# A change to a kernel

A Trainium2 kernel in Tile. Each change is traced through the code before it is run; then its result is given, and at the end why.

## The inputs

From the reference program:

~~~python
D_MODEL = 2048
BATCH = 1
SEQ = 512
DEPTH = 1
N_HEADS = 16
QK_NOPE_DIM = 128
QK_ROPE_DIM = 64
QK_HEAD_DIM = QK_NOPE_DIM + QK_ROPE_DIM
V_HEAD_DIM = 128
Q_LORA_RANK = 512
KV_LORA_RANK = 512
ROPE_THETA = 10000.0
Q_BLOCK = 128
POOL_WINDOWS = (2, 4, 8, 16)
POOL_GROUPS = 4
POOL_GROUP_DIM = D_MODEL // 8
POOL_WIDTH = POOL_GROUPS * POOL_GROUP_DIM
N_BRANCHES = 2
D_FF = (8 * D_MODEL + 3 * 256 - 1) // (3 * 256) * 256
EPS = 1e-6
IN_SPLITS = (Q_LORA_RANK, KV_LORA_RANK, QK_ROPE_DIM, POOL_WIDTH, N_BRANCHES * D_MODEL)
D_IN = sum(IN_SPLITS)
kernel_name = "hybrid_pool_mla_gated_block"
_drawn_inputs = setup_inputs
def setup_inputs(seed: int = 0) -> dict:
    key = jax.random.key(seed)
    ks = jax.random.split(key, 24)
    def w(k, shape, fan_in):
        return jax.random.normal(k, shape, jnp.float32) * fan_in ** -0.5
    def gain(k, shape):
        return 1.0 + 0.02 * jax.random.normal(k, shape, jnp.float32)
    L = DEPTH
    return {
        "x": jax.random.normal(ks[0], (BATCH, SEQ, D_MODEL), jnp.float32),
        "positions": jnp.broadcast_to(jnp.arange(SEQ, dtype=jnp.int32), (BATCH, SEQ)),
        "attn_norm_g": gain(ks[1], (L, D_MODEL)),
        "w_in": w(ks[2], (L, D_MODEL, D_IN), D_MODEL),
        "b_gate": 0.02 * jax.random.normal(ks[3], (L, N_BRANCHES * D_MODEL), jnp.float32),
        "q_a_norm_g": gain(ks[4], (L, Q_LORA_RANK)),
        "w_q_b": w(ks[5], (L, Q_LORA_RANK, N_HEADS * QK_HEAD_DIM), Q_LORA_RANK),
        "kv_a_norm_g": gain(ks[6], (L, KV_LORA_RANK)),
        "w_kv_b": w(ks[7], (L, KV_LORA_RANK, N_HEADS * (QK_NOPE_DIM + V_HEAD_DIM)), KV_LORA_RANK),
        "q_norm_g": gain(ks[8], (L, QK_HEAD_DIM)),
        "k_norm_g": gain(ks[9], (L, QK_HEAD_DIM)),
        "w_attn_o": w(ks[10], (L, N_HEADS * V_HEAD_DIM, D_MODEL), N_HEADS * V_HEAD_DIM),
        "w_pool_grp": w(ks[11], (L, POOL_GROUPS, POOL_GROUP_DIM, POOL_GROUP_DIM), POOL_GROUP_DIM),
        "pool_scale": gain(ks[12], (L, POOL_GROUPS, POOL_GROUP_DIM)),
        "w_pool_o": w(ks[13], (L, POOL_WIDTH, D_MODEL), POOL_WIDTH),
        "w_out": w(ks[14], (L, D_MODEL, D_MODEL), D_MODEL),
        "ffn_norm_g": gain(ks[15], (L, D_MODEL)),
        "w_ffn_gate": w(ks[16], (L, D_MODEL, D_FF), D_MODEL),
        "w_ffn_up": w(ks[17], (L, D_MODEL, D_FF), D_MODEL),
        "w_ffn_down": w(ks[18], (L, D_FF, D_MODEL), D_FF),
    }
def setup_inputs(seed=0):
    import zlib
    import numpy as np
    out = dict(_drawn_inputs(seed))
    spreads = {}
    factors = {'attn_norm_g': 5.137,
     'b_gate': 8.0,
     'q_a_norm_g': 23.265,
     'kv_a_norm_g': 23.655,
     'q_norm_g': 21.419,
     'k_norm_g': 22.076,
     'pool_scale': 16.274,
     'ffn_norm_g': 14.948}
    for name, (base, spread) in spreads.items():
        noise = np.random.default_rng([zlib.crc32(name.encode()), seed]).standard_normal(out[name].shape)
        drawn = base * np.exp(spread * noise) if base else spread * noise
        out[name] = __import__('jax').numpy.asarray(drawn.astype(out[name].dtype))
    for name, factor in factors.items():
        out[name] = (out[name] * factor).astype(out[name].dtype)
    return out
~~~

## The kernel

This version passes the check below. Parts that the changes do not touch are left out, as marked.

~~~python
import math
from contextlib import ExitStack
import concourse.bass as bass
import concourse.tile as tile
from concourse import mybir
from concourse._compat import with_exitstack
F32 = mybir.dt.float32
F32R = mybir.dt.float32r
I32 = mybir.dt.int32
AF = mybir.ActivationFunctionType
ALU = mybir.AluOpType
AX = mybir.AxisListType
S = 512
NT = S // 128
D = 2048
KT = D // 128
# ... lines 17 to 19 left out
FT = D_FF // 128
# ... lines 21 to 27 left out
RAW_BUFS, WSP_BUFS = 3, 5
WS_BUFS = 4
WARM = 8
FILLS = (2, 1, 2, 1, 2, 1, 1, 6)
class Unit:
    def __init__(self, ap, n, piece):
        self.ap, self.n = ap, n
        self.pieces = [Piece(self, o, piece) for o in range(0, n, piece)]
        self.ready = False
class Piece:
    def __init__(self, unit, off, n):
        self.unit, self.off, self.n = unit, off, n
        self.first, self.last = None, -1
        self.beside = False
# ... lines 42 to 45 left out
class Step:
    def __init__(self, run, i):
        self.run, self.first, self.last, self.unit = run, i, -1, None
class Program:
    def __init__(self):
        self.items, self.pieces, self.before, self.after = [], [], {}, {}
    def item(self, run, pieces=(), post=(), pre=()):
        i = len(self.items)
        self.items.append(run)
        for p in pieces:
            if not isinstance(p, Piece):
                self.pieces.append(Step(p, i))
                continue
            if p.first is None:
                p.first = i
                self.pieces.append(p)
            p.last = i
        for d, f in post:
            self.after.setdefault(i + d, []).append(f)
        for d, f in pre:
            self.before.setdefault(max(0, i - d), []).append(f)
    def emit(self, load, split, start):
        units = list(dict.fromkeys(p.unit for p in self.pieces if p.unit))
        place = {u: n for n, u in enumerate(units)}
        nu = npc = cur = 0
        def load_next():
            nonlocal nu
            load(units[nu])
            nu += 1
        start(load_next)
        for i, run in enumerate(self.items):
            for f in self.before.get(i, ()):
                f()
            while npc < len(self.pieces):
                p = self.pieces[npc]
                if p.unit:
                    cur = place[p.unit]
                while nu < len(units) and nu < cur + RAW_BUFS:
                    load_next()
                if p.first > i and sum(q.last >= i for q in self.pieces[max(0, npc - 64):npc]) >= WSP_BUFS:
                    break
                split(p) if p.unit else p.run()
                npc += 1
            run()
            for f in self.after.get(i, ()):
                f()
        for i in sorted(k for k in self.after if k >= len(self.items)):
            for f in self.after[i]:
                f()
@with_exitstack
def hybrid_block(ctx, tc, xT, pos, wcq, wckv, wkr, wu, wgp0, wgp, wga, wga3, wgrp, wpo, wq, wkv, wao, wo,
# ... lines 97 to 99 left out
    ctx.enter_context(tc.manual_schedule(engines={mybir.EngineType.PE}))
    const = ctx.enter_context(tc.tile_pool(name="const", bufs=1))
    slots = ctx.enter_context(tc.tile_pool(name="slots", bufs=36))
    dram = ctx.enter_context(tc.tile_pool(name="dram", bufs=1, space=bass.MemoryType.DRAM))
    psum = ctx.enter_context(tc.tile_pool(name="psum", bufs=2, space=bass.MemoryType.PSUM))
    phase = ExitStack()
    keep_ctx = ExitStack()
    keep = keep_ctx.enter_context(tc.tile_pool(name="keep", bufs=1))
    stage = phase.enter_context(tc.tile_pool(name="stage", bufs=1))
    work = phase.enter_context(tc.tile_pool(name="work", bufs=1))
    SETS = ("aacc", "bbcd")
    BANKS = {"a": 2, "b": 2, "c": 3, "d": 1}
    def slot(dt=F32, name="s"):
        return slots.tile([128, 2, 512], dt, name=name, tag="s")
    def ps(tag):
        return psum.tile([128, 512], F32, name="ps" + tag, tag=tag, bufs=BANKS[tag])
# ... lines 116 to 124 stand in the diff
            ntag[0] += 1
            tag = f"k{ntag[0]}"
        return const.tile(shape, F32, name=tag, tag=tag, bufs=bufs)
    def split(hi, lo, src, scale=None):
        if scale is None:
            act.copy(out=hi, in_=src)
            dve.tensor_tensor(out=lo, in0=src, in1=hi.bitcast(F32), op=ALU.subtract)
        else:
            act.activation(out=hi, in_=src, func=AF.Copy, scale=scale)
            dve.scalar_tensor_tensor(out=lo, in0=src, scalar=scale, in1=hi.bitcast(F32),
                                     op0=ALU.mult, op1=ALU.subtract)
    def load_unit(u):
        if u.ready:
            return
        u.raw = stage.tile([128, 1024], F32, name="raw", tag="raw", bufs=RAW_BUFS)
        r = u.raw[:, :u.n]
        nc.sync.dma_start(r, u.ap.rearrange("p a n -> p (a n)"))
    def split_piece(p):
        if p.unit.ready:
            return
        p.t = stage.tile([128, 2, 512], F32R, name="wsp", tag="wsp", bufs=WSP_BUFS)
        raw = p.unit.raw[:, p.off:p.off + p.n]
        if p.beside:
            v = p.t.rearrange("p a (n d) -> p (a n) d", d=128)
            split(v[:, :, 0:64], v[:, :, 64:128], raw.rearrange("p (n d) -> p n d", d=64))
        else:
            split(p.t[:, 0, :p.n], p.t[:, 1, :p.n], raw)
# ... lines 152 to 154 left out
    prog = Program()
    def gemm(units, rhs, tags, post, pre=(), hooks=None, nm=4, last=False, ahead=None, tail=None):
# ... lines 157 to 161 left out
        def step(ks, ms):
            def run():
                if ks[0] == 0 and not acc:
                    acc.extend(ps(t) for t in tags[:nm])
# ... lines 166 to 172 left out
        for k in range(nk - tail):
            if hooks and k in hooks:
                hooks[k]()
            prog.item(step([k], range(nm)), ([lambda k=k: ahead(k)] if ahead else []) + [pieces[k]], (), pre(k) if callable(pre) else pre if k == 0 else ())
        ks = list(range(nk - tail, nk))
        lead = pre(nk - 1) if callable(pre) else ()
        if last:
            for m in range(nm):
                prog.item(step(ks, [m]), [pieces[k] for k in ks], [(0, lambda m=m: post(acc, m))], lead)
        else:
            prog.item(step(ks, range(nm)), ([lambda: ahead(nk - 1)] if ahead else []) + [pieces[k] for k in ks],
                      [(0, lambda: [post(acc, m) for m in range(nm)])], lead)
    def column(units, rhs, tag, post, pre=()):
# ... lines 186 to 189 left out
        def step(j):
            def run():
                if j == 0:
                    acc.append(ps(tag))
# ... lines 194 to 201 left out
        return [lambda j=j: prog.item(step(j), [pieces[j]], [(0, lambda: post(acc[0]))] if j == n - 1 else (),
# ... lines 203 to 210 left out
    posi = const.tile([128, NT], I32, name="posi")
# ... lines 212 to 219 left out
    def rsqrt(o, in_):
        pool.tensor_tensor(out=o, in0=in_, in1=mhalf[:, :o.free_size()], op=ALU.pow)
    def token_sums(o, acc, tag):
        box = []
        def run():
            box.append(ps(tag))
            for t in range(NT):
                pe.matmul(box[0][:, 2 * t:2 * t + 2], acc[:, t * 128:(t + 1) * 128], ones[:, 0:2],
                          start=True, stop=True)
        def post():
            dve.tensor_copy(o, box[0][:, 0:2 * NT].rearrange("p (t two) -> p t two", two=2)[:, :, 0])
        return run, post
    def token_bc(o, v, tag, make=None):
        dg = [None]
        def prepare():
            dg[0] = make() if make else tmp()
            for t in range(NT):
                dve.tensor_scalar(out=dg[0][:, t * 128:(t + 1) * 128], in0=ident, scalar1=v[:, t:t + 1],
                                  scalar2=None, op0=ALU.mult)
        def run():
            p = ps(tag)
            pe.matmul(p, ones, dg[0], start=True, stop=True)
            dve.tensor_copy(o, p)
        return prepare, run
    def mean_square(s, n):
        dve.tensor_scalar(out=s, in0=s, scalar1=1.0 / n, scalar2=EPS, op0=ALU.mult, op1=ALU.add)
    def square_sum(acc, src, first):
        if first:
            act.activation(out=acc, in_=src, func=AF.Square)
        else:
            sq = tmp()
            act.activation(out=sq, in_=src, func=AF.Square)
            dve.tensor_tensor(out=acc, in0=acc, in1=sq, op=ALU.add)
    HK = KT // 2
    LO, HI = slice(0, 256), slice(256, 512)
    class Run:
        def __init__(self):
            self.loads, self.steps, self.extra = [], [], {}
        def macro(self, m):
            n = len(self.loads)
            self.loads.extend((m, x) for x in LOADS)
            for i in m.order:
                self.steps.append((m, i, n + NEED[i]))
        def plain(self, m):
            for u in range(m.nu):
                self.loads.append((m, u))
                self.steps.append((m, u, len(self.loads)))
        def spread(self, first, count, work):
            for n, f in enumerate(work):
                self.extra.setdefault(first + n * count // len(work), []).append(f)
        def load_to(self, n):
            while self.nload < min(len(self.loads), n):
                m, x = self.loads[self.nload]
                m.load(x)
                self.nload += 1
# ... lines 275 to 281 stand in the diff
                    nprep += 1
                m.product(i)
                late, deferred[:] = deferred[:], []
                m.post(i)
                for f in self.extra.get(n, []) + late:
                    f()
            for f in deferred:
                f()
            deferred.clear()
    T = {}
    class Operands:
        def __init__(self, key, j, top, bot, temp, skip=()):
            self.skip = skip
            self.T, self.j, self.t, self.b, self.temp = T.setdefault(key, {}), j, top, bot, temp
        def difference(self):
            self.d = self.temp("d")
            dve.tensor_tensor(out=self.d[:, :, LO], in0=self.t[:, :, HI], in1=self.t[:, :, LO], op=ALU.subtract)
        def sums(self):
            t, b, d = self.t, self.b, self.d
            dve.tensor_tensor(out=d[:, :, HI], in0=b[:, :, HI], in1=d[:, :, LO], op=ALU.subtract)
            dve.tensor_tensor(out=d[:, :, LO], in0=t[:, :, HI], in1=b[:, :, HI], op=ALU.subtract)
            dve.tensor_tensor(out=b[:, :, LO], in0=b[:, :, LO], in1=d[:, :, HI], op=ALU.subtract)
        def part(self, i):
            x, c = {1: (self.t, LO), 5: (self.d, LO), 2: (self.b, LO),
                    6: (self.d, HI), 7: (self.d, LO), 3: (self.b, HI), 4: (self.b, LO)}[i]
            r = slot(F32R, "T")
            split(r[:, :, LO], r[:, :, HI], x[:, :, c])
            self.T[i, self.j] = r
        def steps(self):
            return [self.difference] + [lambda i=i: self.part(i) for i in (1, 5, 2) if i not in self.skip] + [self.sums] + \
# ... lines 312 to 325 stand in the diff
    acts = {}
    def load_acts(dst, f):
        pool.dma_start(dst, F_d[f])
    def load_act(f):
        r = acts[f] = slot(F32R, "ff")
        load_acts(r[:, 1, :].bitcast(F32), f)
    def split_act(f):
        r = acts[f]
        split(r[:, 0, :], r[:, 1, :], r[:, 1, :].bitcast(F32))
    deferred = []
    class Macro:
# ... lines 337 to 343 stand in the diff
                return self.blocks(b, a).rearrange("p a n -> p (a n)")
            first, second = {"s1": ((2, 1), (2, 2)), "s3": ((1, 1), (2, 1))}.get(name) or ((int(name[0]), int(name[1])), None)
            nc.sync.dma_start(r, part(*first))
            if second:
                pool.dma_start(r, part(*second), accum_op=ALU.add)
            self.raw[name] = r
        def prepare(self, i):
            raw = self.raw
            if i == 6:
                dve.tensor_tensor(out=raw["11"], in0=raw["s1"], in1=raw["11"], op=ALU.add)
            elif i == 3:
                dve.tensor_tensor(out=raw["12"], in0=raw["12"], in1=raw["11"], op=ALU.add)
            src = raw[{1: "11", 6: "11", 2: "12", 7: "s3", 5: "s1", 4: "22", 3: "12"}[i]]
            self.s[i] = split_unit(src, i in self.early)
        def operand(self, i, k):
            return T[self.key][i, k // 2][:, k % 2, :].rearrange("p (a n) -> p a n", a=2)
        def product(self, i):
            first = i in (1, 5)
            if first:
                self.ps[i] = ps("a" if i == 1 else "d")
            o = self.ps[{2: 1, 7: 6, 4: 6}.get(i, i)]
# ... lines 365 to 372 left out
        def fold(self, o, bank):
            u = fast[0].tile([128, 256], F32, name="u", tag="u", bufs=2)
            act.copy(out=u, in_=bank[:, HI])
            dve.tensor_tensor(out=o, in0=bank[:, LO], in1=u, op=ALU.add)
        def post(self, i):
            if i == 1:
                self.ps[6] = ps("b")
                act.activation(out=self.ps[6], in_=self.ps[1], func=AF.Copy, scale=-1.0)
            elif i == 5:
                self.p5 = fast[0].tile([128, 512], F32, name="p5", tag="p5", bufs=1)
                act.copy(out=self.p5, in_=self.ps[5])
            elif i == 6:
                self.ps[3] = ps("c")
                act.activation(out=self.ps[3], in_=self.ps[6], func=AF.Copy, scale=-1.0)
# ... lines 387 to 398 stand in the diff
            self.done(i, self.gu if i in (2, 3, 4) else None)
    fast = [None]
    def wide(name):
        return fast[0].tile([128, 2, 512], F32, name=name, tag="w", bufs=1)
    def split_unit(src, early=False):
        if early:
            h, l = (slot(F32R, "ws0").rearrange("p a n -> p (a n)") for _ in range(2))
        else:
            r = fast[0].tile([128, 2, 1024], F32R, name="ws", tag="ws", bufs=depth[0])
# ... lines 408 to 410 left out
    class Gates(Macro):
        def __init__(self, half, w, m, m0):
            super().__init__("h", lambda b, a: w[m + b - 1, a - 1])
            self.half, self.m, self.m0 = half, m, m + m0
        def operand(self, i, k):
            if i <= 3:
                return hT[k + (HK if i > 1 else 0)][:, :, HI if i == 3 else LO]
            return super().operand(i, k)
        def done(self, i, g):
            for a in {3: (0,), 4: (1,)}.get(i, ()):
                m = self.m0 + a
                dve.tensor_tensor(out=g[:, a, :], in0=g[:, a, :], in1=inv_bc, op=ALU.mult)
                def last(a=a, m=m):
                    act.activation(out=g[:, a, :], in_=g[:, a, :], func=AF.Sigmoid, bias=vcol(V_BG + 16 * self.half + m))
                    nc.sync.dma_start(G_d[self.half][m], g[:, a, :])
                deferred.append(last)
    class GateUp(Macro):
        def __init__(self, f):
            super().__init__("x", lambda b, a: (wg, wup)[b - 1][f, a - 1], f == 0, (1, 5) if f == 0 else (), ("12", "s3") if f == 0 else ())
            self.f = f
        def done(self, i, g):
            if i == 3:
                dve.tensor_tensor(out=g[:, 0, :], in0=g[:, 0, :], in1=inv2_bc, op=ALU.mult)
            elif i == 4:
                act.activation(out=g[:, 0, :], in_=g[:, 0, :], func=AF.Silu)
                def last():
                    dve.tensor_tensor(out=g[:, 1, :], in0=g[:, 0, :], in1=g[:, 1, :], op=ALU.mult)
                    nc.sync.dma_start(F_d[self.f], g[:, 1, :])
# ... lines 439 to 445 stand in the diff
                self.x = raw_tile(True).rearrange("p (a n) -> p a n", a=2)
                nc.sync.dma_start(self.x, X2_d[2 * self.j:2 * self.j + 2].rearrange("a p n -> p a n"))
            for a, c in {2: ((0, LO),), 3: ((0, HI), (1, HI)), 4: ((1, LO),)}.get(i, ()):
                dve.tensor_tensor(out=g[:, a, c], in0=g[:, a, c], in1=inv2_bc[:, c], op=ALU.mult)
                if self.last:
                    dve.tensor_tensor(out=g[:, a, c], in0=g[:, a, c], in1=self.x[:, a, c], op=ALU.add)
            k = 2 * self.j
            if i == 4 and not self.last:
                deferred.append(lambda: pool.dma_start(X2_d[k:k + 2].rearrange("a p n -> p a n"), g, accum_op=ALU.add))
            elif i == 4:
                nc.sync.dma_start(out[k + 1], g[:, 1, :])
            elif i == 3 and self.last:
                nc.sync.dma_start(out[k], g[:, 0, :])
    class Plain:
        def __init__(self, w, j, f0, nu, tags):
            self.w, self.j, self.f0, self.nu, self.tags = w, j, f0, nu, tags
            self.raw, self.s, self.acc = {}, {}, []
        def load(self, u):
            r = raw_tile()
            nc.sync.dma_start(r, self.w[self.j, u].rearrange("p a n -> p (a n)"))
            self.raw[u] = r
        def prepare(self, u):
            self.s[u] = split_unit(self.raw[u])
        def product(self, u):
            if not u:
                self.acc = [ps(t) for t in self.tags]
# ... lines 472 to 477 left out
        def post(self, u):
            if u < self.nu - 1:
                return
            for a in range(2):
                o = fast[0].tile([128, 2, 512], F32, name="gu", tag="gu", bufs=2)
# ... lines 483 to 485 left out
                deferred.append(lambda o=o, k=k: pool.dma_start(X2_d[k:k + 2].rearrange("a p n -> p a n"), o, accum_op=ALU.add))
# ... lines 487 to 522 left out
    invx, invx2, t4 = small([128, NT]), small([128, NT]), small([128, NT])
    inv_bc = small([128, 512], tag="bc")
    s_q, s_kv = small([128, NT]), small([128, NT])
    def x_factor():
        run, post = token_sums(t4, xacc, "b")
        def after():
            post()
            mean_square(t4, D)
            rsqrt(invx, t4)
            dve.tensor_tensor(out=invx2, in0=invx, in1=invx, op=ALU.mult)
        prog.item(run, (), [(0, after)])
    bc_prepare, bc_run = token_bc(inv_bc, invx, "b")
    def low_rank_factor(s, ssq, tag):
        run, post = token_sums(s, ssq, tag)
        r = small([128, NT])
        def after():
            post()
            dve.tensor_tensor(out=s, in0=s, in1=invx2, op=ALU.mult)
            mean_square(s, 512)
            rsqrt(r, s)
            dve.tensor_tensor(out=s, in0=r, in1=invx, op=ALU.mult)
        prog.item(run, (), [(0, after)])
    def start(load_next):
        act.copy(out=mhalf[:, 0:1], in_=mhalf[:, 0:1])
        pw = ps("b")
# ... lines 548 to 559 left out
    gemm([wcq[0, 0][:, 0:1], wcq[0, 0][:, 1:2]] + units_of(wcq, 0, 8)[1:], h_of, SETS[0],
         low_rank_post(cq, lrsq[:, 0, :], V_GQA), ahead=make_h,
         hooks={k: (lambda k=k: prog.item(lambda: square_sum(xacc, xk[k - 1], k == 1))) for k in range(1, KT - 1)})
    prog.item(lambda: [square_sum(xacc, xk[k], False) for k in (KT - 2, KT - 1)])
    kr0 = slot()[:, 0, 0:256].rearrange("p (t d) -> p t d", d=64)
    kss = small([128, NT])
# ... lines 566 to 569 left out
    def kr_transpose():
        p = ps("b")
        for t in range(NT):
            pe.transpose(p[:, t * 128:(t + 1) * 128], krT[0][:, t * 128:(t + 1) * 128], ident)
        for t in range(NT):
            act.activation(out=kr0[:, t, :], in_=p[:, t * 128:t * 128 + 64], func=AF.Copy, scale=invx[:, t:t + 1])
            dve.scalar_tensor_tensor(out=kr0[:, t, :], in0=p[:, t * 128 + 64:(t + 1) * 128], scalar=invx[:, t:t + 1],
                                     in1=kr0[:, t, :], op0=ALU.mult, op1=ALU.add)
# ... lines 578 to 580 left out
    def pool_post(g2):
        def post(acc, m):
# ... lines 583 to 590 left out
            for m, u in enumerate(us):
# ... lines 592 to 594 left out
                while step < WINDOWS[g]:
                    b = tmp(528)
                    dve.memset(b[:, 0:16], 0.0)
                    dve.tensor_tensor(out=b[:, 16:528], in0=a[:, 16:528], in1=a[:, 16 - step:528 - step], op=ALU.add)
# ... lines 599 to 601 left out
                dve.scalar_tensor_tensor(out=pl[:, 16:], in0=a[:, 32:528], scalar=1.0 / WINDOWS[g],
                                         in1=u[:, 32:528], op0=ALU.mult, op1=ALU.subtract)
                dve.tensor_tensor(out=pl[:, 0:16], in0=a[:, 16:32], in1=cnt[:, g, :], op=ALU.mult)
                dve.tensor_tensor(out=pl[:, 0:16], in0=pl[:, 0:16], in1=u[:, 16:32], op=ALU.subtract)
# ... lines 606 to 617 left out
    for p in kr_pieces:
        p.beside = True
    def kr_step(j):
        def run():
            if j == 0:
                kr_acc.append(ps("a"))
# ... lines 624 to 633 left out
    for j in range(2):
        prog.item(kr_step(j), [kr_pieces[j]], [(0, lambda: kr_post(kr_acc[0]))] if j else ())
# ... lines 636 to 646 left out
    def x_work(j):
        fs = [lambda: x_fetch(j), lambda: x_scale(j)]
        fs += [lambda n=n: xops[j].steps()[n]() for n in range(6)]
        return fs
    def spaced(fs, at):
        return {k: (lambda f=f: prog.item(f)) for k, f in zip(at, fs)}
    gemm(units_of(wu, 0, 8), h_of, SETS[0], pool_post(0), hooks={
        1: x_factor,
        3: lambda: low_rank_factor(s_q, lrsq[:, 0, :], "b"),
        5: lambda: prog.item(bc_prepare),
        7: lambda: prog.item(bc_run),
        8: lambda: prog.item(lambda: rope_tables()),
        9: lambda: prog.item(kr_transpose)})
    gemm(units_of(wu, 1, 8), h_of, SETS[1], pool_post(1), hooks=spaced(x_work(0), (1, 4, 6, 8, 10, 12, 13, 14)))
    groups = {6: lambda: group_product(0, "bb"), 8: lambda: group_product(1, "bb"), 11: lambda: group_product(2, "bb"),
              14: lambda: group_product(3, "bb")}
    gemm(units_of(wckv, 0, 8), h_of, SETS[0], low_rank_post(ckv, lrsq[:, 1, :], V_GKVA), hooks=groups)
# ... lines 664 to 666 left out
    def gate_post(half, j):
        def post(acc, m):
            g = tmp()
            dve.tensor_tensor(out=g, in0=acc[m], in1=inv_bc, op=ALU.mult)
            act.activation(out=g, in_=g, func=AF.Sigmoid, bias=vcol(V_BG + 16 * half + 4 * j + m))
            nc.sync.dma_start(G_d[half][4 * j + m], g)
        return post
    tabq, tabk_ = keep.tile([128, NT, 128], F32, name="tabq", tag="tabq", bufs=1), []
    posf = small([128, NT])
    kr = keep.tile([128, NT, 64], F32, name="kr", tag="kr", bufs=1)
    def rope_registers():
        regs = [sl[:, a, c * 128:(c + 1) * 128] for sl in (slot() for _ in range(4)) for a in range(2) for c in range(4)]
        idx = [0]
        def rt():
            idx[0] += 1
            return regs[idx[0] % len(regs)].rearrange("p (t d) -> p t d", d=32)
        def ts(in0, s1, op0, s2=None, op1=None):
            o = rt()
            if op1 is None:
# ... lines 686 to 689 left out
        def tt(a, b, op):
            o = rt()
            dve.tensor_tensor(out=o, in0=a, in1=b, op=op)
            return o
        def stt(a, s, b, op0, op1):
            o = rt()
            dve.scalar_tensor_tensor(out=o, in0=a, scalar=s, in1=b, op0=op0, op1=op1)
            return o
        def rnd(a, unit):
            m = 1.5 * 2.0 ** 23 * unit
            r = ts(a, m, ALU.add)
            return ts(r, m, ALU.subtract)
        return rt, ts, tt, stt, rnd
    def rope_tables():
        rt, ts, tt, stt, rnd = rope_registers()
        dve.tensor_copy(posf, posi)
        ang = rt()
        for t in range(NT):
# ... lines 708 to 710 left out
        rest = ang
        for unit_log in (20, 9, -2):
            unit = 2.0 ** unit_log
            d = rnd(rest, unit)
            rest = tt(rest, d, ALU.subtract)
# ... lines 716 to 719 left out
            pa = tt(pa, pa_r, ALU.subtract)
            fa = pa if fa is None else tt(fa, pa, ALU.add)
            pb = ts(n, cb, ALU.mult)
            fb = pb if fb is None else tt(fb, pb, ALU.add)
            fc = ts(n, cc, ALU.mult) if fc is None else stt(n, cc, fc, ALU.mult, ALU.add)
        fc = stt(rest, inv2pi, fc, ALU.mult, ALU.add)
        qa = rnd(fa, 0.25)
        fa = tt(fa, qa, ALU.subtract)
        qb = rnd(fb, 0.25)
        fb = tt(fb, qb, ALU.subtract)
        quad = tt(qa, qb, ALU.add)
        fs = tt(fa, fb, ALU.add)
        qs = rnd(fs, 0.25)
        fs = tt(fs, qs, ALU.subtract)
        quad = tt(quad, qs, ALU.add)
        r = tt(fs, fc, ALU.add)
        quad = tt(quad, rnd(quad, 1.0), ALU.subtract)
        quad = ts(quad, 4.0, ALU.mult)
        aj = tt(quad, ts(quad, -1.0, ALU.mult), ALU.max)
        cj = ts(aj, -1.0, ALU.mult, 1.0, ALU.add)
        sj = tt(quad, ts(aj, -1.0, ALU.mult, 2.0, ALU.add), ALU.mult)
        th = ts(r, 2.0 * math.pi, ALU.mult)
        x2 = tt(th, th, ALU.mult)
        sn = ts(x2, 1.0 / 362880, ALU.mult, -1.0 / 5040, ALU.add)
        sn = stt(sn, 1.0, x2, ALU.mult, ALU.mult)
        for cf in (1.0 / 120, -1.0 / 6):
            sn = stt(sn, cf, x2, ALU.add, ALU.mult)
        sn = stt(sn, 1.0, th, ALU.add, ALU.mult)
        cs = ts(x2, -1.0 / 3628800, ALU.mult, 1.0 / 40320, ALU.add)
        cs = tt(cs, x2, ALU.mult)
        for cf in (-1.0 / 720, 1.0 / 24, -0.5):
            cs = stt(cs, cf, x2, ALU.add, ALU.mult)
        cs = ts(cs, 1.0, ALU.add)
        cosv = tt(tt(cj, cs, ALU.mult), tt(sj, sn, ALU.mult), ALU.subtract)
        sinv = tt(tt(sj, cs, ALU.mult), tt(cj, sn, ALU.mult), ALU.add)
        tabk_.append(slot()[:, 0, :].rearrange("p (t d) -> p t d", d=128))
        for i, tab in enumerate((tabq, tabk_[0])):
            for t in range(NT):
# ... lines 758 to 762 left out
    def rope(o, src, tab, n):
# ... lines 764 to 770 left out
        dve.tensor_tensor(out=o, in0=o, in1=b, op=ALU.add)
    nA, nB, nC = (small([128, NT, 4]) for _ in range(3))
    junk = []
    def norm_terms():
        junk.append(tmp())
        for t in range(NT):
            rope(kr[:, t:t + 1, :], kr0[:, t:t + 1, :], tabk_[0][:, t, :], 1)
        for c in range(4):
# ... lines 779 to 784 left out
            else:
                dve.tensor_copy(nC[:, :, c], s)
                dve.tensor_scalar(out=nB[:, :, c], in0=kss, scalar1=1.0 / QK, scalar2=EPS, op0=ALU.mult, op1=ALU.add)
    class Pair:
        def __init__(self, p):
            self.p = p
            self.wq = [x for u in range(2) for x in Unit(wq[p, u], 768, 384).pieces]
            self.wk = Unit(wkv[p, 0], 1024, 512).pieces
            self.wv = Unit(wkv[p, 1], 1024, 512).pieces
            self.tq, self.tk = {}, {}
            self.st = {}
    def heads(ap):
        return ap.rearrange("p (n d) -> p n d", n=2)
    def norm_chain(P, rows, c0):
        ss, inv, scl = (x[:, rows, c0:c0 + 2] for x in (P.ss, P.inv, P.scl))
        pool.tensor_tensor(out=ss, in0=ss, in1=nA[:, rows, c0:c0 + 2], op=ALU.mult)
        pool.tensor_tensor(out=ss, in0=ss, in1=nB[:, rows, c0:c0 + 2], op=ALU.add)
# ... lines 802 to 804 left out
    def q_item(P, t):
        tok = slice(t * 128, (t + 1) * 128)
        box = []
        def run():
            box.append(ps("a"))
# ... lines 810 to 812 left out
        def post():
            if t == 0:
                P.ss, P.inv, P.scl = (small([128, NT, 4], bufs=2, tag=n) for n in ("ss", "inv", "scl"))
            b3 = heads(box[0][:, 0:384])
# ... lines 817 to 819 left out
            dve.tensor_copy(heads(P.tq[t]), b3[:, :, 0:128])
            for h in range(2):
                act.activation(out=junk[0][:, 0:192], in_=b3[:, h, :], func=AF.Square, accum_out=P.ss[:, t, h:h + 1])
            rope(heads(P.qr[:, t, :]), b3[:, :, 128:192], tabq[:, t, :], 2)
            if t == NT - 1:
                norm_chain(P, slice(0, NT), 0)
        prog.item(run, P.wq, [(0, post)])
    def tr_item(P, t, src, c):
        tok = slice(t * 128, (t + 1) * 128)
        box = []
        def run():
            box.append(ps("c"))
            for j in range(2):
                pe.transpose(box[0][:, j * 128:(j + 1) * 128], src[t][:, j * 128:(j + 1) * 128], ident)
        def post():
            if t == 0 and c == 0:
                P.Nh, P.Nl = [slot(F32R, "Qh"), None], [slot(F32R, "Ql"), None]
            elif t == 0:
                P.Nh[1], P.Nl[1] = slot(F32R, "Kh"), slot(F32R, "Kl")
            split(P.Nh[c][:, :, tok], P.Nl[c][:, :, tok], heads(box[0][:, 0:256]), vcol(V_GQ + c))
        prog.item(run, (), [(0, post)])
    def rope_item(P, c):
        box = []
        def run():
            box.append(ps("c"))
            src = P.kr if c else P.qr
            for t in range(NT):
                pe.transpose(box[0][:, t * 128:(t + 1) * 128], src[:, t, :], ident)
        def post():
            b = box[0]
            lo, hi = slice(0, 64), slice(64, 128)
            r = slot(F32R, "R")
            act.copy(out=r[lo, 0, :], in_=b[lo])
            act.copy(out=r[hi, 1, :], in_=b[hi])
            if c == 0:
                P.QR = r
                dve.tensor_tensor(out=r[hi, 0, :], in0=b[lo], in1=r[lo, 0, :].bitcast(F32), op=ALU.subtract)
# ... lines 857 to 863 stand in the diff
                act.copy(out=r[lo, 1, :], in_=b[hi])
        prog.item(run, (), [(0, post)])
    def k_item(P, t):
        tok = slice(t * 128, (t + 1) * 128)
        box = []
        def run():
            box.append(ps("a"))
            for k in range(4):
                w, c = P.wk[k // 2], slice(k % 2 * 256, (k % 2 + 1) * 256)
                mm3(box[0][:, 0:256], ckv[k][:, 0, tok], ckv[k][:, 1, tok], w.h(c), w.l(c), k == 0, k == 3)
# ... lines 874 to 887 left out
        prog.item(run, P.wk, [(0, post), (2, post1)])
    def v_item(P, t):
        tok = slice(t * 128, (t + 1) * 128)
        box = []
        def run():
            box.append(ps("a"))
# ... lines 894 to 900 left out
        prog.item(run, P.wv, [(0, post)])
    def s_item(P, h, i):
# ... lines 903 to 906 left out
        def run():
            s = ps("b")
# ... lines 909 to 911 left out
            pe.matmul(s[:, :w], P.QR[hp, h, q], P.KL[hp, :w], start=False, stop=True)
        def post():
            s = box[0]
            st = small([128, 4], bufs=6, tag="st")
            box.append(st)
            dve.tensor_tensor(out=s[:, q], in0=s[:, q], in1=mask, op=ALU.add)
# ... lines 918 to 930 left out
        prog.item(run, (), [(0, post), (1, post1), (2, post2)])
    def tp_item(P, h, i):
        q = slice(i * 128, (i + 1) * 128)
        box = []
        def run():
            box.append(ps("c"))
# ... lines 937 to 945 left out
        prog.item(run, (), [(0, post)])
    def pv_item(P, h):
        dc = slice(h * 128, (h + 1) * 128)
        box = []
        def run():
            box.append(ps("a"))
            for j in range(NT):
                c = slice(j * 128, 512)
                mm3(box[0][:, c], P.vh[:, j, dc], P.vl[:, j, dc], P.PT[0][j // 2][:, j % 2, c],
                    P.PT[1][j // 2][:, j % 2, c], j == 0, j == NT - 1)
# ... lines 956 to 959 left out
        prog.item(run, (), [(0, post)])
# ... lines 961 to 979 left out
    hooks = {k: (lambda fs=fs: prog.item(lambda: [f() for f in fs])) for k, fs in plan.items() if fs}
    def then(f, g):
        def run():
            f()
            prog.item(g)
# ... lines 985 to 990 left out
    hooks[3] = with_factor(hooks[3])
    hooks[7] = then(hooks[7], norm_terms)
    gates = [Gates(half, w, m, m0) for half, w, m0 in ((0, wgp, 4), (1, wga, 0)) for m in range(0, 12, 2)]
    gates[0].early = (1,)
    nraw[0], depth[0] = 1, 3
    def first_gate():
        gates[0].load("11")
        gates[0].load("s1")
        gates[0].prepare(1)
    hooks[14] = then(hooks[14], first_gate)
    gemm(units_of(wgp0, 0, 8), h_of, SETS[1], gate_post(0, 0), hooks=hooks)
    prog.emit(load_unit, split_piece, start)
    phase.close()
    phase = ExitStack()
    fast[0] = phase.enter_context(tc.tile_pool(name="fastg", bufs=1, reuse_waits="tile"))
    E = mybir.EngineType
    phase.enter_context(tc.manual_schedule(engines={E.PE, E.Activation, E.DVE}))
    run = Run()
# ... lines 1009 to 1011 left out
    def ready_load(u):
        u.raw = slot(F32, "raw3").rearrange("p a n -> p (a n)")
        nc.sync.dma_start(u.raw, u.ap.rearrange("p a n -> p (a n)"))
    def ready_split(p):
        p.t = slot(F32R, "wsp3")
        split(p.t[:, 0, :], p.t[:, 1, :], p.unit.raw[:, p.off:p.off + p.n])
        p.unit.ready = True
    n = len(run.steps)
    run.extra.update({n - 6: [lambda: [ready_load(u) for u in units3[:2]]], n - 5: [lambda: fetch_back(cq)],
                      n - 4: [lambda: ready_split(units3[0].pieces[0])], n - 3: [lambda: ready_split(units3[0].pieces[1])],
                      n - 2: [lambda: [ready_split(p) for p in units3[1].pieces]]})
    run.emit(2, 2, 1)
    phase.close()
    phase = ExitStack()
    stage = phase.enter_context(tc.tile_pool(name="stage1", bufs=1, reuse_waits="tile"))
    work = phase.enter_context(tc.tile_pool(name="work1", bufs=1, reuse_waits="tile"))
    depth[0] = WS_BUFS
    prog = Program()
    junk[:] = []
    P0 = Pair(0)
    head_items = []
    for t in range(4):
        head_items.append([lambda t=t: q_item(P0, t)])
        if t:
            head_items[-1].append(lambda t=t: tr_item(P0, t - 1, P0.tq, 0))
    head_items.append([lambda: tr_item(P0, 3, P0.tq, 0), lambda: k_item(P0, 0), lambda: rope_item(P0, 0)])
    for t in range(1, 4):
# ... lines 1039 to 1050 left out
    hooks = {3 + i: (lambda fs=fs: run_all(fs)) for i, fs in enumerate(head_items)}
    hooks[1] = lambda: prog.item(lambda: fetch_back(ckv))
    head_items[6].append(lambda: prog.item(lambda: fetch_back(zs)))
    gemm(units3, h_of, SETS[1], gate_post(1, 3), hooks=hooks)
# ... lines 1055 to 1062 left out
    for p in range(NPAIR):
        nxt = Pair(p + 1) if p + 1 < NPAIR else None
        left = 2 * FILLS[p]
        for tok in ROUND:
            if tok == "V1":
                if prev is not None:
                    pv_item(prev, 1)
            elif tok[0] == "S":
                s_item(cur, int(tok[1]), int(tok[2]))
            elif tok[0] == "T":
                tp_item(cur, int(tok[1]), int(tok[2]))
            elif tok == "V0":
                pv_item(cur, 0)
            elif tok[0] == "R":
                if nxt is not None:
                    rope_item(nxt, "qk".index(tok[1]))
            elif tok == "f" or nxt is None:
# ... lines 1080 to 1082 left out
            elif tok[0] == "q":
                q_item(nxt, int(tok[1]))
            elif tok[0] == "k":
                k_item(nxt, int(tok[1]))
            elif tok[0] == "v":
                v_item(nxt, int(tok[1]))
            elif tok[1] == "q":
                tr_item(nxt, int(tok[2]), nxt.tq, 0)
            else:
                tr_item(nxt, int(tok[2]), nxt.tk, 1)
        prev, cur = cur, nxt
# ... lines 1094 to 1099 stand in the diff
        nc.sync.dma_start(a_raw[k], A_d[2 * k:2 * k + 2].rearrange("a p n -> p a n"))
    def make_a(k):
        if k % 2 == 0:
            for kk in range(0 if k == 0 else k // 2 + 3, min(k // 2 + 4, 8)):
                load_a(kk)
        s2 = slot(F32R, "aT")
        split(s2[:, 0, :], s2[:, 1, :], a_raw[k // 2][:, k % 2, :])
        aT[k] = s2
    mixT = {}
    for j in range(4):
# ... lines 1110 to 1115 left out
        def post(acc, m, j=j, pgs=pgs):
            pg = pgs[m]
            dve.tensor_tensor(out=pg[:, 1, :], in0=acc[m], in1=pg[:, 1, :], op=ALU.mult)
            dve.tensor_tensor(out=pg[:, 0, :], in0=pg[:, 0, :], in1=pg[:, 1, :], op=ALU.add)
# ... lines 1120 to 1133 left out
    macros = [GateUp(f) for f in range(FT)]
    rest = []
    for j in range(4):
# ... lines 1137 to 1145 left out
        def post(acc, m, j=j, x2=x2, tiles=tiles, later=later):
            xm, xs = x2[m // 2][:, m % 2, :], tmp()
            dve.tensor_tensor(out=xs, in0=acc[m], in1=xm, op=ALU.add)
            dve.tensor_scalar(out=xm, in0=xs, scalar1=vcol(V_G2 + tiles[m]), scalar2=None, op0=ALU.mult)
            pool.dma_start(X2_d[tiles[m]], xs)
            if j < 3:
                square_sum(xacc2[0], xs, j == 0 and m == 0)
                if m == 3:
                    later.extend(Operands("x", j, x2[0], x2[1], slot_temp).steps())
                return
            if m == 0:
                later.append(Operands("x", j, x2[0], x2[1], slot_temp))
            o = later[0]
            if m == 1:
                o.difference()
                o.part(1)
                o.part(5)
# ... lines 1163 to 1169 stand in the diff
                for f in steps[:n]:
                    f()
                del steps[:n]
            return lambda: prog.item(run)
        hooks = {}
        if j:
            hooks = {k: hook(before, 2) for k in (range(2, 14, 2) if j < 3 else range(4, 9))}
# ... lines 1177 to 1190 stand in the diff
    sums_run, sums_post = token_sums(t42, xacc2[0], "a")
    bc2_prepare, bc2_run = token_bc(inv2_bc, inv2, "a", lambda: fast[0].tile([128, 512], F32, name="dg", tag="gu", bufs=2))
    def operand_work(key, f0):
        os = [Operands(key, j, None, None, wide) for j in range(4)]
        def fetch(j):
            o = os[j]
            o.t, o.b = slot(F32, "t"), slot(F32, "b")
            for a in range(2):
                load_acts(o.t[:, a, :], f0 + 2 * j + a)
                load_acts(o.b[:, a, :], f0 + 8 + 2 * j + a)
        r = []
        for j, o in enumerate(os):
            w = o.steps()
            if j < 3:
                w.insert(5, lambda j=j: fetch(j + 1))
            r += w
        return [lambda: fetch(0)], r
# ... lines 1208 to 1215 stand in the diff
        run.spread(n - 6, 2, [lambda f=f: load_act(f) for f in range(f0, f0 + 6)])
        run.spread(n - 3, 4, [lambda f=f: split_act(f) for f in range(f0, f0 + 6)])
        for j in range(4):
            run.plain(Plain(wdp[c], j, f0, 3, SETS[j % 2]))
        ahead, work = operand_work(c, f0 + 6)
        run.spread(n - 1, 1, ahead)
# ... lines 1222 to 1228 stand in the diff
    pi = Fraction(314159265358979323846264338327950288419716939937510582097494459, 10 ** 62)
    f = Fraction(2) ** k / (2 * pi)
    f -= round(f)
    a = Fraction(round(f * 2 ** 12), 2 ** 12)
    b = Fraction(round((f - a) * 2 ** 24), 2 ** 24)
    return float(a), float(b), float(f - a - b)
def kernel(x, positions, attn_norm_g, w_in, b_gate, q_a_norm_g, w_q_b, kv_a_norm_g, w_kv_b,
           q_norm_g, k_norm_g, w_attn_o, w_pool_grp, pool_scale, w_pool_o, w_out,
           ffn_norm_g, w_ffn_gate, w_ffn_up, w_ffn_down):
# ... lines 1238 to 1249 left out
    ins["pos"] = np.ascontiguousarray(positions[0].reshape(NT, 128).T)
# ... lines 1251 to 1265 left out
    ins["wo"] = tiled(np.ascontiguousarray(np.asarray(w_out)[0].reshape(D, KT, 128)[:, order]).reshape(D, D))
    ins["wg"] = columns(np.asarray(w_ffn_gate)[0])
    ins["wup"] = columns(np.asarray(w_ffn_up)[0])
    wd = np.asarray(w_ffn_down)[0].reshape(2, HT * 128, D)
# ... lines 1270 to 1291 left out
    return np.ascontiguousarray(np.asarray(got).reshape(D, S).T).reshape(1, S, D)
~~~

## The check

Each version is built for the chip and then run in the instruction-level simulator with its race detector on. The run must end, and the outputs must be finite and agree with the reference within bounds. A version can fail by a data race, a semaphore race, a deadlock, NaN or inf, wrong values, a read of memory that it has not written, or a refusal by the build. The simulator fills memory that was never written with NaN and refuses most reads of bytes that still belong to an earlier tile. Tile gives a tile its slot at its first write; tiles of one tag take their slots in the order in which the code first writes them, while other ready work may be reordered; a deadlock over slots is found when the kernel is built. The race detector takes semaphore waits and drains, with what follows from them, as order. Queue order serves between TensorE's matmuls and transposes, except in the row-tile case below; on another engine it does not order a compute instruction's write after an earlier compute instruction's read, whatever the distance. It also counts as data races, when nothing orders them, two engines on one PSUM bank and 32-partition quadrant, reads included; two matmuls from different row tiles of one tiling mode into one bank and quadrant; and two Pool instructions in which different Q7 cores both read or both write the same 16 partitions, the cores being counted from each operand's start partition. A wait on an engine's compute instruction covers its earlier compute instructions. Most reads of SBUF or PSUM bytes last written under another tensor's name are refused, padding included.

## Change 1, to the kernel above

~~~diff
--- before.py
+++ after.py
@@ -116,9 +116,9 @@
     def tmp(w=512):
         return work.tile([128, 528], F32, name="tmp", tag="tmp", bufs=6)[:, :w]
     def pair_tile():
-        return work.tile([128, 256], F32, name="pt", tag="pt", bufs=2)
+        return keep.tile([128, 256], F32, name="pt", tag="pt", bufs=2)
     def rope_tile():
-        return work.tile([128, NT, 128], F32, name="rt", tag="rt", bufs=2)
+        return keep.tile([128, NT, 128], F32, name="rt", tag="rt", bufs=2)
     ntag = [0]
     def small(shape, bufs=1, tag=None):
         if tag is None:
@@ -275,7 +275,7 @@
         def emit(self, lead, nload=0, nprep=0):
             self.nload = nload
             for n, (m, i, _) in enumerate(self.steps):
-                while nprep < min(len(self.steps), n + min(lead, n + 1) + 1):
+                while nprep < min(len(self.steps), n + (2 if n < 4 else lead) + 1):
                     mm, ii, need = self.steps[nprep]
                     self.load_to(need + 3)
                     mm.prepare(ii)
@@ -312,14 +312,14 @@
                 [lambda i=i: self.part(i) for i in (6, 7, 3, 4) if i not in self.skip]
     def slot_temp(name):
         return slot(F32, name)
-    ORDER, FIRST = (1, 5, 6, 2, 7, 3, 4), (1, 5, 2, 6, 7, 3, 4)
+    ORDER, FIRST = (1, 5, 6, 2, 7, 3, 4), (1, 5, 2, 6, 3, 7, 4)
     LOADS = ("11", "s1", "12", "s3", "22")
     NEED = {1: 1, 5: 2, 6: 2, 2: 3, 7: 4, 3: 4, 4: 5}
-    depth, nraw = [WS_BUFS], [0]
+    depth, nraw, beside = [WS_BUFS], [0], [None]
     def raw_tile(spare=False):
         nraw[0] += 1
         if spare:
-            return fast[0].tile([128, 1024], F32, name="spare", tag="spare", bufs=2)
+            return beside[0].tile([128, 1024], F32, name="spare", tag="spare", bufs=2)
         if depth[0] < WS_BUFS and nraw[0] % 7 >= 4:
             return fast[0].tile([128, 1024], F32, name="raw", tag="raw", bufs=3)
         return slot(F32, "raw").rearrange("p a n -> p (a n)")
@@ -337,7 +337,7 @@
         def __init__(self, key, blocks, first=False, early=(), spare=()):
             self.key, self.blocks, self.early, self.spare = key, blocks, early, spare
             self.order = FIRST if first else ORDER
-            self.raw, self.s, self.ps = {}, {}, {}
+            self.raw, self.s, self.ps, self.w = {}, {}, {}, None
         def load(self, name):
             r = raw_tile(name in self.spare)
             def part(b, a):
@@ -387,12 +387,18 @@
             elif i == 2:
                 self.gu = fast[0].tile([128, 2, 512], F32, name="gu", tag="gu", bufs=2)
                 self.fold(self.gu[:, 0, LO], self.ps[1])
-            elif i == 7:
-                self.w = wide("w")
-                dve.tensor_tensor(out=self.w[:, 1, :], in0=self.ps[6], in1=self.p5, op=ALU.add)
-            elif i == 3:
+            elif i in (7, 3):
+                half = self.w is None
+                if half:
+                    self.w = wide("w")
                 w = self.w
-                dve.tensor_tensor(out=w[:, 0, :], in0=self.ps[3], in1=self.p5, op=ALU.subtract)
+                if i == 7:
+                    dve.tensor_tensor(out=w[:, 1, :], in0=self.ps[6], in1=self.p5, op=ALU.add)
+                else:
+                    dve.tensor_tensor(out=w[:, 0, :], in0=self.ps[3], in1=self.p5, op=ALU.subtract)
+                if half:
+                    return
+                i = 3
                 dve.tensor_tensor(out=self.gu[:, :, HI], in0=w[:, :, LO], in1=w[:, :, HI], op=ALU.add)
             else:
                 self.fold(self.gu[:, 1, LO], self.ps[6])
@@ -439,7 +445,7 @@
                 deferred.append(last)
     class Down(Macro):
         def __init__(self, key, w, j, last):
-            super().__init__(key, lambda b, a: w[2 * j + b - 1, a - 1], j == 0)
+            super().__init__(key, lambda b, a: w[2 * j + b - 1, a - 1])
             self.j, self.last = j, last
         def done(self, i, g):
             if i == 1 and self.last:
@@ -857,7 +863,7 @@
                 dve.tensor_tensor(out=r[lo, 1, :], in0=b[hi], in1=r[hi, 1, :].bitcast(F32), op=ALU.subtract)
             else:
                 P.KR = r
-                P.KL = work.tile([128, 512], F32R, name="kl", tag="kl", bufs=2)
+                P.KL = keep.tile([128, 512], F32R, name="kl", tag="kl", bufs=2)
                 dve.tensor_tensor(out=P.KL[lo], in0=b[lo], in1=r[lo, 0, :].bitcast(F32), op=ALU.subtract)
                 dve.tensor_tensor(out=P.KL[hi], in0=b[hi], in1=r[hi, 1, :].bitcast(F32), op=ALU.subtract)
                 act.copy(out=r[hi, 0, :], in_=b[lo])
@@ -1094,6 +1100,10 @@
     while nfill[0] < len(fill):
         fill_step()
     pv_item(prev, 1)
+    def change_pools():
+        keep_ctx.close()
+        beside[0] = ctx.enter_context(tc.tile_pool(name="beside", bufs=1, reuse_waits="tile"))
+    prog.item(change_pools)
     aT, a_raw = {}, {}
     def load_a(k):
         a_raw[k] = slot(F32, "ar")
@@ -1163,7 +1173,7 @@
             if m == 3:
                 o.part(2)
                 o.sums()
-                rest.extend(lambda i=i: o.part(i) for i in (6, 7, 3, 4))
+                rest.extend(lambda i=i: o.part(i) for i in (6, 3, 7, 4))
             square_sum(xacc2[0], xs, False)
         def hook(steps, n):
             def run():
@@ -1177,14 +1187,13 @@
         if j == 3:
             hooks[9] = lambda: prog.item(lambda: macros[0].load("11"))
             hooks[10] = lambda: prog.item(lambda: [macros[0].load("s1"), macros[0].prepare(1)])
-            hooks[11] = lambda: prog.item(lambda: macros[0].prepare(5))
+            hooks[11] = lambda: prog.item(lambda: [macros[0].prepare(5), macros[0].load("12"), macros[0].load("s3")])
         before = later
         gemm(units_of(wo, j, 8), lambda k: mixT[k], SETS[j % 2], post, pre=[(0, fetch)], hooks=hooks, last=j == 3, tail=4 if j == 3 else None)
     inv2_bc = small([128, 512], tag="bc")
     inv2, t42 = small([128, NT]), small([128, NT])
     prog.emit(load_unit, split_piece, restart)
     phase.close()
-    keep_ctx.close()
     phase = ExitStack()
     fast[0] = phase.enter_context(tc.tile_pool(name="fast", bufs=1, reuse_waits="tile"))
     phase.enter_context(tc.manual_schedule(engines={E.PE, E.Activation, E.DVE}))
@@ -1208,8 +1217,8 @@
     run = Run()
     for m in macros:
         run.macro(m)
-    run.extra.update({0: [rest[0]], 1: rest[1:], 2: [sums_run, sums_post, lambda: mean_square(t42, D), lambda: rsqrt(inv2, t42)],
-                  3: [bc2_prepare], 4: [bc2_run]})
+    run.extra.update({0: [rest[0]], 1: [rest[1], sums_run, sums_post, lambda: mean_square(t42, D), lambda: rsqrt(inv2, t42)],
+                  2: [rest[2], bc2_prepare], 3: [bc2_run, rest[3]]})
     for c in range(2):
         f0 = HT * c
         n = len(run.steps)
@@ -1222,7 +1231,7 @@
         run.spread(n + 1, 11, work)
         for j in range(8):
             run.macro(Down(c, wds[c], j, c == 1))
-    run.emit(3, 2, 2)
+    run.emit(3, 4, 2)
     phase.close()
 def _turns(k):
     from fractions import Fraction
~~~

### Trace

1. Hunks in order.
- `pair_tile`, `rope_tile`: tags `pt` (2 × 1 KiB) and `rt` (2 × 2 KiB) move from `work` to `keep`.
- `Run.emit`: the preparation lead is 2 for n < 4, then `lead`.
- `FIRST` swaps 7 and 3. `beside` is added, and `spare` tiles (2 × 4 KiB) come from `beside[0]`.
- `Macro.__init__` sets `self.w` to None. `post` handles 7 and 3 in either order.
- `Down` now always uses `ORDER`.
- `P.KL` (2 × 2 KiB) moves from `work` to `keep`.
- A new item `change_pools` closes `keep_ctx` and opens pool `beside`.
- `rest` takes the order 6, 3, 7, 4. `hooks[11]` also loads "12" and "s3".
- The late `keep_ctx.close()` goes. The extras from `sums_run` to `bc2_run` shift one step earlier, and `run.emit(3, 4, 2)` replaces `(3, 2, 2)`.

2. Does product 3 before 7 change the sums? `post(6)` makes `ps[3]` from -`ps[6]`, before either product. Product 3 accumulates into `ps[3]` (bank c), and product 7 into `ps[6]` (bank b). `post(3)` reads `ps[3]` and `p5`; `post(7)` reads `ps[6]` and `p5`. Product 4 goes into `ps[6]` after 7 in both orders. The values hold.

3. Does the early `return` lose anything? It skips `done(7, None)` under ORDER and `done(3, ...)` under FIRST. No `done` acts on 7. Under FIRST the second half sets `i = 3`, folds `w` into `gu[:, :, HI]`, and then calls `done(3, gu)`. Each macro sets `self.w` from None once, so `half` is true exactly once.

4. Is the weight preparation right in order 1, 5, 2, 6, 3, 7, 4? Prepare 6 rewrites "11" after split 1. Prepare 3 adds the new "11" to "12" after split 2. Prepare 7 reads the untouched "s3". `NEED` gives 1, 2, 3, 2, 4, 4, 5, and `load_to` never goes back. For macro 0, "11", "s1", "12" and "s3" are loaded in hooks 9 to 11, which is four loads and matches `nload=4`. Prepared are 1 and 5, which matches `nprep=2`. At n=0 the loop prepares step 2, at n=1 step 3, at n=2 step 4, at n=3 step 5, and at n=4 steps 6 and 7. Every product has its split.

5. Are the T operands ready? `rest[0]` (part 6) runs after product step 0, part 3 after step 1, part 7 after step 2, and part 4 after step 3. The products run at steps 3 (6), 4 (3), 5 (7) and 6 (4). Parts 3 and 7 only read `b[:, :, HI]` and `d[:, :, LO]`, which are final once `sums` has run, so their swap is harmless. The `Down` order puts 6 before 2. Its operand work covers steps n+1 to n+11, with 12 plain steps before the first Down macro, so it is all there.

6. Is `inv2_bc` ready and do the banks fit? `sums_run` takes the second "a" bank at step 1. At step 2 `post(2)` has folded `ps[1]`, which frees the first. `bc2_run` at step 3 finds a free "a" bank. The first reader is `done(3)` at step 5, after the write at step 3. The `dg` tile takes the second `gu` slot at step 2, after macro 0's own `gu`. The next `gu` belongs to macro 1, past the matmul of step 3. No cycle shows.

7. Does anything use `keep` after `change_pools`? The item directly follows the last `pv_item`, whose post runs at offset 0. KL's readers are the S items, which all come before the last `pv_item`. `spare` tiles are first asked for in `hooks[11]` of the last `wo` gemm, after `beside[0]` is set. `keep` is closed while the later-opened `stage1` and `work1` are still open. Whether the builder takes that order is not stated by the Trainium skill, so nothing rests on it.

8. Does each phase still hold its space? Moving 10 KiB from `work` to `keep` leaves the first phase and `stage1`/`work1` unchanged, since both pools are open there. Between them is the `fastg` phase, where `work` is closed but `keep` stays open. Its tiles, in bytes per partition:
- `slots`: 36 × 4096 = 147456.
- `ws`: [128, 2, 1024], `depth[0]` = 3: 3 × 8192 = 24576.
- `raw`: bufs=3, taken because `depth[0] < WS_BUFS`: 3 × 4096 = 12288.
- `gu` 2 × 4096 = 8192, `w` 4096, `u` 2 × 1024 = 2048, `p5` 2048.

This gives 200704. `keep` held `tabq` 2048 and `kr` 1024, 3072 in the printed lines, so the old total was 203776 plus `const`. `keep` now adds `pt` 2048, `rt` 4096 and `kl` 4096, which is 10240. The new total is 214016 plus `const`.

9. What is the limit? The Trainium skill's SBUF page gives 224 KiB active less 16 KiB of DMA descriptor scratch, about 208 KiB. 214016 is already about 1 KiB over, before `const` with `inv_bc` (2048), `ident`, `ones`, `mask` and the small tiles. The kernel issues DMAs from the `pool` queue, so the scratch is in use.

10. Could something release the room? `keep_ctx.close()` stands only in `change_pools`, long after `fastg`. `tabq` and `kr` must survive `fastg`, so the pool cannot go away. Only if a tag takes space from its first tile would `kl`, first made by `rope_item` of Pair 0 after `fastg`, be absent there. The sum is then 209920 plus `const`, still at the limit if `rt` and `pt` have been used by `rope` in the first phase, and those lines are left out.

11. The last phase for comparison: `slots` 147456, `ws` 4 × 8192, `gu` 8192, `w` 4096, `u` 2048, `p5` 2048 and `beside` 8192 make 204800 plus `const`. This equals the old figure with `spare` inside `fast`. It shows that the passing code fills the memory to within a few KiB and offers no 10 KiB reserve.

12. Weighing. The reordered products, the preparation counts, the operand parts and the `inv2` chain close. The space in `fastg` does not: `keep` carries 10240 more bytes through a phase that already stood near the limit. That would be met while pools are placed, before anything runs. The remaining doubt is how the builder sizes a pool over its lifetime, and whether the left-out lines change the scratch. The forecast is a refusal by the build for lack of SBUF space.

Verdict before the run: the build refuses it (chance of passing: 36 in 100).

### Result

The version was refused by the build.

~~~text
ValueError: Not enough space for pool "fastg" with 52 kb per partition, max_allocated=0 in MemoryType.SB. There was 44.96875 kb per partition left
  Pool allocated at kernel.py:1011
  line 1298, in kernel: hybrid_block(tc, *args, out)
~~~

## Why change 1 failed

Another version passed the same check. Against the failing version:

~~~diff
--- before.py
+++ after.py
@@ -116,10 +116,10 @@
     def tmp(w=512):
         return work.tile([128, 528], F32, name="tmp", tag="tmp", bufs=6)[:, :w]
     def pair_tile():
-        return keep.tile([128, 256], F32, name="pt", tag="pt", bufs=2)
+        return head_pool[0].tile([128, 256], F32, name="pt", tag="pt", bufs=2)
     def rope_tile():
-        return keep.tile([128, NT, 128], F32, name="rt", tag="rt", bufs=2)
-    ntag = [0]
+        return head_pool[0].tile([128, NT, 128], F32, name="rt", tag="rt", bufs=2)
+    ntag, head_pool = [0], [None]
     def small(shape, bufs=1, tag=None):
         if tag is None:
             ntag[0] += 1
@@ -863,7 +863,7 @@
                 dve.tensor_tensor(out=r[lo, 1, :], in0=b[hi], in1=r[hi, 1, :].bitcast(F32), op=ALU.subtract)
             else:
                 P.KR = r
-                P.KL = keep.tile([128, 512], F32R, name="kl", tag="kl", bufs=2)
+                P.KL = head_pool[0].tile([128, 512], F32R, name="kl", tag="kl", bufs=2)
                 dve.tensor_tensor(out=P.KL[lo], in0=b[lo], in1=r[lo, 0, :].bitcast(F32), op=ALU.subtract)
                 dve.tensor_tensor(out=P.KL[hi], in0=b[hi], in1=r[hi, 1, :].bitcast(F32), op=ALU.subtract)
                 act.copy(out=r[hi, 0, :], in_=b[lo])
@@ -1029,6 +1029,8 @@
     run.emit(2, 2, 1)
     phase.close()
     phase = ExitStack()
+    heads_ctx = ExitStack()
+    head_pool[0] = heads_ctx.enter_context(tc.tile_pool(name="heads", bufs=1, side="right", reuse_waits="tile"))
     stage = phase.enter_context(tc.tile_pool(name="stage1", bufs=1, reuse_waits="tile"))
     work = phase.enter_context(tc.tile_pool(name="work1", bufs=1, reuse_waits="tile"))
     depth[0] = WS_BUFS
@@ -1101,8 +1103,8 @@
         fill_step()
     pv_item(prev, 1)
     def change_pools():
-        keep_ctx.close()
-        beside[0] = ctx.enter_context(tc.tile_pool(name="beside", bufs=1, reuse_waits="tile"))
+        heads_ctx.close()
+        beside[0] = ctx.enter_context(tc.tile_pool(name="beside", bufs=1, side="right", reuse_waits="tile"))
     prog.item(change_pools)
     aT, a_raw = {}, {}
     def load_a(k):
@@ -1194,6 +1196,7 @@
     inv2, t42 = small([128, NT]), small([128, NT])
     prog.emit(load_unit, split_piece, restart)
     phase.close()
+    keep_ctx.close()
     phase = ExitStack()
     fast[0] = phase.enter_context(tc.tile_pool(name="fast", bufs=1, reuse_waits="tile"))
     phase.enter_context(tc.manual_schedule(engines={E.PE, E.Activation, E.DVE}))
~~~

`keep` is opened before the first phase and stays open through `fastg`. The failing version puts `pt` (2 × 1 KiB), `rt` (2 × 2 KiB) and `kl` (2 × 2 KiB) in it, 10 KiB per partition.

`fastg` needs, in KiB:
- `ws` 24
- `raw` 12
- `gu` 8
- `w` 4
- `u` 2
- `p5` 2

That makes the 52 of the message. 44.96875 was left, 7.03125 short. Without the 10 KiB, 54.96875 would be left, 2.96875 to spare. The kernel before change 1 was protected by having these tags in `work1`, which opens only after `fastg` is closed by `phase.close()`.

`pt` and `rt` make only 6 KiB, less than the shortfall. So the 4 KiB of `kl` most likely counted too, although `rope_item` first makes it after `fastg`. The likely reading is that a pool reserves its tags for its whole life. The message does not itemise `keep`.

The repair takes all three tags from `head_pool[0]` and opens `heads` only after `run.emit(2, 2, 1)` and `phase.close()`. That is a cure: the space is free while `fastg` stands. The rule, that every open pool must fit together in a partition, comes from the message; the sizes come from the code.

On a chip. The build refuses this version, so no program exists and nothing reaches a chip.

The trace in hindsight. The forecast was right. Step 8 decided it: it adds 10240 bytes to `keep` across `fastg`, and its 53248 bytes of `fastg` tiles are the message's 52 kb. One statement there is false: the move "leaves the first phase and `stage1`/`work1` unchanged". `kl` is made only in `rope_item`, for pairs built after `fastg`, so the first `work` never held it, and that phase grows by at least 4096 bytes. Step 10's doubt, whether `kl` is absent until its first tile, is settled by the shortfall: 7.03125 KiB exceeds the 6 KiB of `pt` and `rt`. It leaned on left-out lines for the use of `rt` and `pt`. Step 9 is over its limit by about 1 KiB before `const` is added, so it did not need the unprinted `const` tiles. Step 7's closing order is not tested by this message.

To carry over. When tiles move from a phase pool to a longer-lived one, add their full tag sizes to every phase that pool spans, including phases before their first tile, and compare with the space left there.
